# A change to a kernel

A Trainium2 kernel in raw Bass. Each change is traced through the code before it is run; then its result is given, and at the end why.

## The inputs

From the reference program:

~~~python
D_MODEL = 1024
BATCH = 1
SEQ = 512
DEPTH = 2
CHUNK = 64
N_MIXERS = 2
N_A = (DEPTH + 1) // 2
N_B = DEPTH // 2
D_RNN = D_MODEL
RG_BLOCKS = 4
RG_BW = D_RNN // RG_BLOCKS
CONV_W = 4
RG_C = 8.0
SB_HEADS = 16
SB_HEAD_DIM = D_MODEL // SB_HEADS
Q_BLOCK = 128
D_FF = int(math.ceil(8 * D_MODEL / 3 / 256) * 256)
RMS_EPS = 1e-6
DEPTH_2 = 1
GRID_W = 64
HEAD_DIM = 64
NA_HEADS = 8
NA_KH_MAX = 8
NA_KW = 16
NA_QBLK = 16
NA_BAND = 2 * NA_KW
NA_W = NA_HEADS * HEAD_DIM
GQA_HEADS = 8
GQA_KV_HEADS = 2
GQA_QBLK = 128
ROPE_THETA = 10000.0
GQA_Q_W = GQA_HEADS * HEAD_DIM
GQA_KV_W = GQA_KV_HEADS * HEAD_DIM
MEM_TOKENS = 256
MEM_HEADS = 4
MEM_HEAD_DIM = 128
MEM_W = MEM_HEADS * MEM_HEAD_DIM
N_BRANCH = 3
BRANCH_WIDTH = 512
GATE_W = N_BRANCH * D_MODEL
IN_W = 3 * NA_W + GQA_Q_W + 2 * GQA_KV_W + MEM_W + GATE_W
N_EXPERTS = 16
EC_CAPACITY_FACTOR = 2
D_FF_EXPERT = 1024
LN_EPS = 1e-5
DN_ALPHA = (2 * DEPTH_2) ** 0.25
DN_BETA = (8 * DEPTH_2) ** -0.25
NEG_INF = -1e30
def setup_inputs(seed=0):
    out = dict(first_inputs(seed))
    for name, value in second_inputs(seed + 1).items():
        if name != "x":
            out[name + "_2"] = value
    return out
def setup_inputs(seed=0):
    import zlib
    import numpy as np
    out = dict(_drawn_inputs(seed))
    spreads = {}
    factors = {'norm_mix_g': 2.92,
     'a_b_r': 8.0,
     'a_b_i': 8.0,
     'b_gate_2': 8.0,
     'na_rpb_2': 29.273,
     'gqa_q_gain_2': 8.0,
     'gqa_k_gain_2': 8.0,
     'ln2_b_2': 2.75}
    for name, (base, spread) in spreads.items():
        noise = np.random.default_rng([zlib.crc32(name.encode()), seed]).standard_normal(out[name].shape)
        drawn = base * np.exp(spread * noise) if base else spread * noise
        out[name] = __import__('jax').numpy.asarray(drawn.astype(out[name].dtype))
    for name, factor in factors.items():
        out[name] = (out[name] * factor).astype(out[name].dtype)
    return out
~~~

## The kernel

This version passes the check below. Parts that the changes do not touch are left out, as marked.

~~~python
import math
from collections import namedtuple
from contextlib import ExitStack
import numpy as np
import concourse.bass as bass
from concourse import mybir
F = mybir.dt.float32
R = mybir.dt.float32r
B16 = mybir.dt.bfloat16
ALU = mybir.AluOpType
ACT = mybir.ActivationFunctionType
AX = mybir.AxisListType
T = 512
D = 1024
DC = 8
# ... lines 16 to 20 left out
NRAW = 6
# ... lines 22 to 38 left out
NVEC = _at
# ... lines 40 to 50 left out
class Signal:
    def __init__(self, sem, known, step=1):
        self.sem, self.known, self.step, self.n, self.at = sem, known, step, 0, {}
    def did(self, *event):
        self.n += self.step
        self.at[event] = self.n
        return self.sem, self.step
    def also(self, *event):
        self.at[event] = self.n
# ... lines 60 to 63 left out
class Order:
    def __init__(self):
        self.steps, self.units, self.groups = [], [], {}
        self.bank, self.before = {}, {}
        self.free, self.freed = list(range(8)), {}
    def add(self, *step):
        self.steps.append(step)
    def claim(self, *key):
        b = self.free.pop(0)
        self.bank[key], self.before[key] = b, self.freed.get(b)
    def release(self, key, signal, *event):
        b = self.bank[key]
        assert b not in self.free
        self.freed[b] = (signal, event)
        self.free.append(b)
# ... lines 79 to 83 left out
    def group(self, key, units, rhs, fresh=False, n=T, k0=0):
        parts = [u if isinstance(u, Part) else Part(self.unit(*u), 0, u[2], True) for u in units]
# ... lines 86 to 96 left out
    def lin(self, key, units, rhs, fresh=False, n=T, k0=0):
        self.group(key, units, rhs, fresh, n, k0)
        self.tiles(key, 0, self.groups[key].total)
    def lin_steps(self, key, units, rhs, done, fresh=False, n=T, size=4):
# ... lines 101 to 116 left out
def rglru_order(o):
# ... lines 118 to 145 left out
    def out(c, last):
        key = ("out", 0, c, "last") if last else ("out", 0, c)
        add_x(o, key, c)
        if last or c > 3:
            o.add("high", 1, c)
            o.add("low", 1, c)
# ... lines 152 to 154 left out
    halves = [("win", (8, slice(None), slice(4 * i, 4 * i + 4)), 4) for i in range(2)]
# ... lines 156 to 256 left out
    for half in range(2):
# ... lines 258 to 274 left out
def sb_order(o):
    def project():
        for c in range(DC):
            for i in range(3):
                def done(c=c, i=i):
# ... lines 280 to 289 left out
        for c in range(0, DC, 2):
            def done(c=c):
# ... lines 292 to 330 left out
        o.freed[b] = ("soft", ("t", DC - 1, b // 3))
# ... lines 332 to 344 left out
def mixer2_order(o):
# ... lines 346 to 359 left out
        o.bank[key], o.before[key] = b, obank[b]
# ... lines 361 to 366 left out
    def gate(g, d, size=4):
        def done():
# ... lines 369 to 372 left out
    def branch(g, d, size=4):
        def done():
# ... lines 375 to 382 left out
    def mem_query(h):
        def done():
# ... lines 385 to 443 left out
    def rope(name, tile, size=4):
        def done():
# ... lines 446 to 459 left out
    def values_gq():
        def done():
# ... lines 462 to 511 left out
    def na_pair(c):
        def project():
            for i, name in enumerate(("nq", "nk", "nv")):
                def done(name=name):
# ... lines 516 to 574 left out
        o.freed[b] = obank[b]
# ... lines 576 to 580 left out
    for tb in range(4):
        for h in range(2):
            o.claim("mix", tb, h)
    o.add("residual")
    us = []
    for k in range(DC):
        us.append(o.unit("w2o", (slice(None), slice(None), k), 8))
        o.add("split", us[k] + AHEAD)
        if k < 5:
            o.add("mix", k, us[k], range(4))
    return us
def experts_order(o, us):
    def block(tb, *between):
        for k in range(5, DC):
            o.add("mix", k, us[k], (tb,))
# ... lines 596 to 602 stand in the diff
    def turned(tb):
        def run():
            for h in range(2):
                o.claim("xt", tb, h)
# ... lines 607 to 610 left out
    def logits(tb, a=0, b=DC):
# ... lines 612 to 616 left out
    o.claim("lg")
# ... lines 618 to 624 left out
    o.claim("warm")
    o.add("affinity")
    o.release(("lg",), "route", "lg")
    o.claim("aft")
    o.add("turn_af")
    o.add("warm", 50)
    o.release(("warm",), "ex", "warm")
    o.add("topk")
    o.release(("aft",), "route", "out", 0)
    o.claim("wkt")
    o.claim("pos")
# ... lines 636 to 638 left out
    def gather(q, d):
        o.claim("ga", q, d)
        o.add("gather", q, d)
        o.release(("ga", q, d), "xs", q, d)
    def scatter(i, *tbs):
        for tb in tbs:
            for h in range(2):
                o.claim("sc", i, tb, h)
                o.add("scatter", i, tb, h)
                o.release(("sc", i, tb, h), "xup", "sc", i, tb, h)
    def back(c):
        if c == 0:
            o.add("ident")
        if c:
            o.claim("xb", c - 1)
            o.add("back_turn", c - 1)
            o.release(("xb", c - 1), "xup", "back", c - 1)
        if c < DC:
# ... lines 657 to 666 stand in the diff
            o.claim("h", i, n)
        if i == 0:
            o.add("one_hot", 0)
            gather(0, 0)
            gather(0, 1)
        for k in range(8):
            if i % 2 and i < 7:
                gather(q + 1, k)
            o.add("up", i, k)
            if i == 0 and k + 2 < 8:
                gather(0, k + 2)
            if i == 7 and 1 <= k < 5:
# ... lines 679 to 685 stand in the diff
            back(DC)
        for n in range(2):
            o.add("silu", i, n)
            o.release(("h", i, n), "silu", i, n)
# ... lines 690 to 692 left out
        elif i < 7:
            scatter(i - 1, *range(4))
        if i % 2 == 0:
            o.claim("gw", q)
            o.add("slot_gates", q)
            o.release(("gw", q), "xs", "gw", q)
            for j in range(2):
                o.claim("gt", "e", q, j)
# ... lines 701 to 704 left out
        for half in range(2):
            o.claim("ht", i, half)
            o.add("h_turn", i, half)
# ... lines 708 to 745 stand in the diff
    ffn_order(o, 0, 2)
    sb_order(o)
    ffn_order(o, 1, 4)
# ... lines 749 to 752 left out
def program(nc, I, OUT, plan, stop=None):
    o = whole_order()
    S = {}
    with ExitStack() as ctx:
# ... lines 757 to 761 left out
        PS = ctx.enter_context(nc.psum_tensor("PS", [128, 8, 512], F))
        X = sb("X", [128, DC, T])
        V = sb("V", [128, NVEC])
        C = sb("C", [128, NCST])
        LC = sb("LC", [128, 16])
# ... lines 767 to 769 left out
        SM = sb("SM", [128, 16])
# ... lines 771 to 778 left out
        RAW = [sb(f"RAW{i}", [128, 1024], F, dense) for i in range(NRAW)]
# ... lines 780 to 839 left out
        NV, BI = [None] * 2, [None] * 2
# ... lines 841 to 857 left out
        XF = sb("XF", [128, 4, D], F, pa)
        pa.close()
        XL = sb("XL", [128, 4, D], R, px)
        early = [sb(f"SL{i}", [128, 2048], F, px) for i in range(3)]
        XH = sb("XH", [128, 4, D], R, px)
# ... lines 863 to 869 left out
        GT = [sb("GT0", [128, T], R, px), None]
# ... lines 871 to 874 left out
        HT = sb("HT", [128, DC, 128], F, px)
# ... lines 876 to 886 left out
        SL = early + late + once + x_slots
        assert CST["bones"] + 2048 <= CST["iota"] and len(early) == NEARLY and len(SL) == NRING + len(ONCE)
        BN = sb("BN", [128, 4, 2, 6], F, px)
# ... lines 890 to 893 left out
        IR = sb("IR", [128, 128], R, px)
        px.close()
        d_vec, d_cst, d_out = signal("d_vec", 16), signal("d_cst", 16), signal("d_out", 16)
# ... lines 897 to 901 left out
        lin, red, att, tr, ex = (signal(n) for n in ("lin", "red", "att", "tr", "ex"))
        whs, hi, sq, root, gate, soft, prob, turn, silu, yout, xnat, lnx = (signal(n) for n in (
            "whs", "hi", "sq", "root", "gate", "soft", "prob", "turn", "silu", "yout", "xnat", "lnx"))
        wlo, summed, lo, rsv, scaled, conv, xup, turned, stick, smax, masked, gated, roped, route, xs, mul, ln = (
# ... lines 906 to 908 left out
        def vec(n, i=0):
            return V[:, VEC[n] + i:VEC[n] + i + 1]
        def cst(n, a=0, w=128):
            return C[:, CST[n] + a:CST[n] + a + w]
        ident, ones, bones, anti = cst("ident"), cst("ones"), cst("bones"), cst("anti")
# ... lines 914 to 922 left out
        def rows(tb, h):
            return X[:, 4 * h:4 * h + 4, 128 * tb:128 * tb + 128]
        def bank(*key):
            return PS[:, o.bank[key], :]
# ... lines 927 to 934 left out
        def freed(*key):
            name, event = o.before[key]
            return S[name](*event)
        def slot(i):
            if i in ONCE:
                return NRING + ONCE.index(i)
            return (i - sum(j < i for j in ONCE)) % NRING
        loads, last_in = [], {}
# ... lines 943 to 952 stand in the diff
                if u == 2:
                    e.wait_ge(*d_x[2]())
                if u >= NRAW:
                    e.wait_ge(*wlo("u", u - NRAW))
                src = I[name][idx]
                if name in ("wbo", "w2o") and len(idx) == 3 and isinstance(idx[2], int):
                    src = src.rearrange("c p n -> p c n")
                elif name == "wout" and isinstance(idx[0], slice):
                    src = src.rearrange("c p a n -> p c a n")
                dst = RAW[u % NRAW][:, 0:nt * 128]
# ... lines 963 to 969 stand in the diff
                elif i == 7:
                    e.wait_ge(*lo("g", DC - 1))
                elif i == NEARLY - 1:
                    e.wait_ge(*gated("upto"))
                elif i == NEARLY:
                    e.wait_ge(*lin("mix", 3, 1))
                elif i == ONCE[2]:
                    e.wait_ge(*ex("lg", 3))
# ... lines 978 to 989 stand in the diff
            for i in range(2):
                e.memset(XB[i][:, 0:4], 0.0).then_inc(*pool.did("pad", i))
            for kind, *a in o.steps:
# ... lines 993 to 1006 left out
                elif kind == "m2_consts":
                    e.wait_ge(*xup("d", 1, 1, DC - 1))
                    e.dma_start(MF, I["mem"]).then_inc(*d_mem.did())
                elif kind == "na_bias":
# ... lines 1011 to 1017 left out
                    for p in range(2):
                        for r in range(8):
                            src = bass.AP(I["rpb"].tensor, (2 * c + p) * 465 + 31 * r, [[1, 16], [31, 8], [1, 48]])
                            dst = BI[c % 2][16 * r:16 * r + 16, p, :].rearrange("i (a w) -> i a w", a=8)
                            e.dma_start(dst, src).then_inc(*d_bias[c % 2].did(c, p, r))
                elif kind == "na_mask":
                    c, cb = a
                    f = BAND[cb] - 16 * cb + 16
                    if c:
                        e.wait_ge(*tr("nt", c - 1, cb))
# ... lines 1028 to 1037 left out
                elif kind == "x_turn":
                    tb, = a
                    e.wait_ge(*tr("xt", tb, 1))
                    e.wait_ge(*hi("xh", tb))
                    e.tensor_tensor(XL[:, tb, :], XF[:, tb, :], XH[:, tb, :].bitcast(F), ALU.subtract).then_inc(
# ... lines 1043 to 1076 left out
        def act_program(e):
            for c in range(DC):
                e.dma_start(X[:, c, :], I["x"][:, c, :]).then_inc(*d_x[c].did())
            for kind, *a in o.steps:
# ... lines 1081 to 1106 left out
                elif kind == "taps":
# ... lines 1108 to 1112 left out
                    e.activation(XC[s][:, :], XB[p][:, 4:T + 4], ACT.Identity, bias=vec("cb", c),
                                 scale=vec("cw", 24 + c)).then_inc(*gate.did("tap", c))
# ... lines 1115 to 1128 left out
                elif kind == "sigmoid":
# ... lines 1130 to 1133 left out
                    e.activation(RI[p][:, w, :], bank("ri", n, p, w), ACT.Sigmoid,
                                 bias=vec(("br", "bi")[w], 2 * n + p)).then_inc(*gate.did("ri", n, p, w))
# ... lines 1136 to 1165 left out
                elif kind == "swiglu":
                    l, half, f = a
# ... lines 1168 to 1197 left out
                elif kind == "gate2":
# ... lines 1199 to 1201 left out
                    e.activation(G, G, ACT.Tanh, bias=HB[:, 8 * g + d:8 * g + d + 1], scale=0.5).then_inc(*gate.did("g", g, d))
# ... lines 1203 to 1219 left out
                elif kind == "rope_b":
                    name, = a
                    e.wait_ge(*red("rope", name))
                    e.activation(ST[:, :], bank("rope_n", name), ACT.Sqrt, bias=vec("eps", 0), scale=1.0 / 64).then_inc(
                        *root.did("rope", name))
                elif kind == "gqa_score":
# ... lines 1226 to 1228 left out
                    for y in range(2):
                        if 4 * c + u >= 2:
                            e.wait_ge(*tr("gt2", *divmod(4 * c + u - 2, 4), y))
                        e.activation(PG[2 * k + y][:, :], bank("gs", c, u, y), ACT.Exp, bias=SM[:, 8 * k + 2 + y:8 * k + 3 + y],
                                     scale=0.125, accum_out=SM[:, 8 * k + 4 + y:8 * k + 5 + y]).then_inc(
# ... lines 1234 to 1245 left out
                elif kind == "na_score":
# ... lines 1247 to 1249 left out
                    for y in range(2):
                        e.activation(BM[u][:, y, :], BM[u][:, y, :], ACT.Exp, bias=SM[:, 8 * k + 2 + y:8 * k + 3 + y],
# ... lines 1252 to 1263 left out
                        e.activation(by_row(YP[0][:, 0, c, :]), by_column(bank("no", c)), ACT.Copy).then_inc(*hi.did("b", c))
                elif kind == "merged":
                    d, = a
# ... lines 1267 to 1273 stand in the diff
                elif kind == "norm":
                    n, tb = a
# ... lines 1276 to 1282 stand in the diff
                    tb, = a
                    e.wait_ge(*tr("xt", tb, 0))
                    e.activation(rows(tb, 0), bank("xt", tb, 0).rearrange("p (c t) -> p c t", c=4), ACT.Copy).then_inc(
                        *xnat.did(tb))
                    e.wait_ge(*ln("x", 0, tb))
                    if tb == 0:
                        e.wait_ge(*wlo("u", nu - 1))
                    e.activation(XH[:, tb, :], XF[:, tb, :], ACT.Copy).then_inc(*hi.did("xh", tb))
# ... lines 1291 to 1293 left out
                elif kind == "silu":
                    i, n = a
                    e.wait_ge(*ex("h", i))
                    if i:
                        e.wait_ge(*tr("ht", i - 1, n))
                    if i == NBACK:
                        e.wait_ge(*tr("xb", DC - 2 + n))
                    e.activation(HG[:, 512 * n:512 * n + 512], bank("h", i, n), ACT.Silu).then_inc(*silu.did(i, n))
                elif kind == "scatter_t":
                    q, j = a
                    if q:
                        e.wait_ge(*ex("sc", 2 * (q - 1) + j, 3, 1))
                    e.wait_ge(*tr("gt", "e", q, j))
                    e.activation(GT[j][:, :], bank("gt", "e", q, j), ACT.Copy).then_inc(*turn.did("gt", q, j))
                elif kind == "h_turn":
                    i, half = a
# ... lines 1310 to 1316 stand in the diff
                    e.activation(YOH[:, 512 * n:512 * n + 512], bank("y", i, n), ACT.Copy, scale=GA[:, i:i + 1]).then_inc(
                        *hi.did("y2", i, n))
                elif kind == "ident":
                    e.activation(IR[:, :], ident, ACT.Copy).then_inc(*hi.did("ident"))
                elif kind == "back":
                    c, = a
                    e.wait_ge(*ex("xr", c))
                    e.wait_ge(*(tr("xb", c - 2) if c >= 2 else tr("ht", NBACK - 1, 1)))
                    if c == 0:
                        e.wait_ge(*xs("alpha"))
                    e.activation(HG[:, 512 * (c % 2):512 * (c % 2) + 512], bank("xr", c), ACT.Identity,
                                 bias=LC[:, 8 + c:9 + c], scale=LC[:, c:c + 1]).then_inc(*back.did(c))
                elif kind == "halves":
                    tb, = a
                    for h in range(2):
# ... lines 1332 to 1342 stand in the diff
            e.wait_ge(*whs("u", u))
            e.tensor_tensor(wl, raw, wh.bitcast(F), ALU.subtract).then_inc(*wlo.did("u", u))
        def dve_low(e, dst, src, high, *event):
            e.wait_ge(*hi(*event))
            e.tensor_tensor(dst, src, high.bitcast(F), ALU.subtract).then_inc(*lo.did(*event))
        def dve_scaled(e, dst, src, done, event, m=1.0, r=None):
            r = RS[:, 0:T] if r is None else r
            e.wait_ge(*lin(*done))
            if m == 1.0:
                e.tensor_tensor(dst, src, r, ALU.mult).then_inc(*scaled.did(*event))
            else:
                e.scalar_tensor_tensor(out=dst, in0=src, scalar=m, in1=r, op0=ALU.mult, op1=ALU.mult).then_inc(
                    *scaled.did(*event))
        def dve_softmax_max(e, key, Sc, k, scale):
            m, nm = SM[:, 4 * k:4 * k + 1], SM[:, 4 * k + 1:4 * k + 2]
            if Sc is not None:
                e.wait_ge(*att(*key))
                e.tensor_reduce(m, Sc, AX.X, ALU.max).then_inc(*masked.did(*key))
            e.wait_ge(*masked(*key))
            e.tensor_scalar(nm, m, -scale, None, ALU.mult).then_inc(*smax.did("m", *key))
# ... lines 1363 to 1368 left out
        def dve_program(e):
            for kind, *a in o.steps:
# ... lines 1371 to 1454 left out
                elif kind == "swiglu":
                    l, half, f = a
# ... lines 1457 to 1464 left out
                    e.tensor_copy(IB[:, 0:128], ident).then_inc(*stick.did("ident"))
# ... lines 1466 to 1594 left out
                elif kind == "gqa_score":
                    c, u = a
                    k = 8 * (u % 2)
                    for y in range(2):
                        if y == 0:
                            e.wait_ge(*att("gs", c, u))
                        e.tensor_reduce(SM[:, k + y:k + y + 1], bank("gs", c, u, y), AX.X, ALU.max).then_inc(
# ... lines 1602 to 1624 left out
                elif kind == "nv":
                    c, = a
                    if c:
                        e.wait_ge(*tr("nvn", c - 1, 1))
                    e.wait_ge(*lin(*o.last(("nv", c))))
# ... lines 1630 to 1649 left out
                        e.tensor_scalar(BM[u][:, y, :], BM[u][:, y, :], SM[:, k + 6 + y:k + 7 + y], None,
                                        ALU.mult).then_inc(*smax.did("p", "ns", c, u, y))
                elif kind == "na_values":
                    c, u = a
# ... lines 1654 to 1663 stand in the diff
                    n, tb = a
                    r = SD[:, 1, tb:tb + 1]
                    e.wait_ge(*lnx("sd", n, tb))
                    e.reciprocal(r, SD[:, 0, tb:tb + 1]).then_inc(*ln.did("rs", n, tb))
# ... lines 1668 to 1674 stand in the diff
                elif kind == "x_turn":
                    tb, = a
                    e.wait_ge(*tr("xt", tb, 1))
                    e.tensor_copy(rows(tb, 1), bank("xt", tb, 1).rearrange("p (c t) -> p c t", c=4)).then_inc(
                        *route.did("xt", tb))
                elif kind == "affinity":
                    lg = AF[:, :].rearrange("p (a e) -> p a e", a=4)
                    m4, bc = SM[:, 0:4], SM[:, 0:4].unsqueeze(2).to_broadcast([128, 4, 16])
                    e.wait_ge(*ex("lg", 3))
# ... lines 1684 to 1686 left out
                    e.tensor_reduce(m4, lg, AX.X, ALU.max).then_inc(*route.did("max"))
# ... lines 1688 to 1690 left out
                    e.tensor_reduce(m4, lg, AX.X, ALU.add).then_inc(*route.did("sum"))
                    e.wait_ge(*route("sum"))
# ... lines 1693 to 1695 left out
                elif kind == "topk":
                    e.wait_ge(*tr("aft"))
# ... lines 1698 to 1705 left out
                elif kind == "upto":
                    e.wait_ge(*wlo("u", nu - 1))
                    e.tensor_tensor(UT[:, 0:128], ident, cst("tri"), ALU.is_ge).then_inc(*gated.did("upto", "tri"))
                    e.tensor_copy(UT[:, 128:256], ones).then_inc(*gated.did("upto"))
                elif kind == "places":
                    e.wait_ge(*tr("wkt"))
                    e.tensor_scalar(CH[:, :], bank("wkt")[:, 0:64], 0.0, None, ALU.is_lt).then_inc(*route.did("chosen"))
                    e.wait_ge(*ex("pos"))
# ... lines 1714 to 1717 left out
                elif kind == "one_hot":
                    q, = a
                    if q:
                        e.wait_ge(*tr("gt", "e", q - 1, 1))
# ... lines 1722 to 1724 left out
                    parts = (slice(0, 4),) if q else (slice(0, 2), slice(2, 4))
# ... lines 1726 to 1729 left out
                elif kind == "gather":
                    q, d = a
                    e.wait_ge(*ex("ga", q, d))
                    if q:
                        e.wait_ge(*ex("w", 12 * (2 * q - 1) + d))
# ... lines 1735 to 1741 left out
                elif kind == "slot_gates":
                    q, = a
                    e.wait_ge(*ex("gw", q))
# ... lines 1745 to 1750 left out
                elif kind == "back_turn":
                    c, = a
                    e.wait_ge(*tr("xb", c))
                    e.tensor_tensor(X[:, c, :], X[:, c, :], bank("xb", c), ALU.add).then_inc(*xup.did("back", c))
                elif kind == "scatter" and a[0] < 7:
                    i, tb, h = a
                    y, new = rows(tb, h), bank("sc", i, tb, h).rearrange("p (c t) -> p c t", c=4)
                    e.wait_ge(*ex("sc", i, tb, h))
                    if i == NBACK - 1 and tb + h == 0:
                        e.wait_ge(*xup("back", DC - 1))
                    if i == 0:
                        e.tensor_copy(y, new).then_inc(*xup.did("sc", i, tb, h))
                    else:
                        e.tensor_tensor(y, y, new, ALU.add).then_inc(*xup.did("sc", i, tb, h))
                elif kind == "y_out":
                    i, n = a
                    e.wait_ge(*hi("y2", i, n))
                    e.scalar_tensor_tensor(out=YOL[:, 512 * n:512 * n + 512], in0=bank("y", i, n), scalar=GA[:, i:i + 1],
                                           in1=YOH[:, 512 * n:512 * n + 512].bitcast(F), op0=ALU.mult,
                                           op1=ALU.subtract).then_inc(*lo.did("y2", i, n))
                elif kind == "halves":
                    tb, = a
                    for h in range(2):
# ... lines 1774 to 1784 stand in the diff
            for u, first, nt, ends in g.units:
                wh, wl = WH[u % NSPL], WL[u % NSPL]
                for t in range(nt):
                    if k0 <= k < k1:
# ... lines 1789 to 1793 left out
                        w = slice(128 * (first + t), 128 * (first + t) + 128)
# ... lines 1795 to 1797 left out
                        if t == nt - 1 and ends:
                            m.then_inc(*lin.did("u", u))
                            if k == g.total - 1:
                                lin.also("g", *key)
                        elif k == g.total - 1:
                            m.then_inc(*lin.did("g", *key))
                    k += 1
        def pe_operand(e, g, key, k):
            if g.rhs == "h":
                if g.fresh:
                    e.wait_ge(*lo("h", {"x": 0, "g": 1 + 2 * key[1], "qkv": 2, "qm": 4}[key[0]], k))
                return HH[:, k, :], HL[:, k, :]
            if g.rhs == "y":
                if g.fresh:
                    e.wait_ge(*lo("y", k))
                return YH[:, k, :], YL[:, k, :]
            if g.rhs == "o":
                if g.fresh:
                    e.wait_ge(*lo("o", k))
                return OH[:, k, :], OL[:, k, :]
            if g.rhs == "mem":
                if g.fresh:
                    e.wait_ge(*lo("mem", k))
                return MMH[:, k, :], MML[:, k, :]
            if g.rhs == "g":
                if g.fresh:
                    e.wait_ge(*lo("g", k))
                return GH[:, k, :], GL[:, k, :]
            kind, l, *half = g.rhs if len(g.rhs) > 2 else (*g.rhs, None)
            if kind == "m":
                if g.fresh:
                    e.wait_ge(*lo("m", l, half[0], k))
                return MH[l][:, k, :], ML[l][:, k, :]
            if g.fresh:
                e.wait_ge(*lo("b", 4 * l + k))
            return YP[l % 2][:, 0, k, :], YP[l % 2][:, 1, k, :]
        def pe_turn(e, key, parts):
            for j, src in enumerate(parts):
                m = e.transpose(bank(*key)[:, 128 * j:128 * j + 128], src, ident)
                if j == len(parts) - 1:
                    m.then_inc(*tr.did(*key))
        def pe_program(e):
            for kind, *a in o.steps:
# ... lines 1841 to 2048 left out
                elif kind == "mix":
# ... lines 2050 to 2054 left out
                    for tb in tbs:
                        xh, xl = (G[:, k, 128 * tb:128 * tb + 128] for G in (GH, GL))
                        for h in range(2):
                            out, cols = bank("mix", tb, h), slice(512 * h, 512 * h + 512)
# ... lines 2059 to 2098 left out
                elif kind == "places":
# ... lines 2100 to 2111 left out
                    m.then_inc(*ex.did("pos"))
                elif kind == "gather":
                    q, d = a
                    e.wait_ge(*freed("ga", q, d))
                    if d == 0:
                        e.wait_ge(*(xs("hot", q) if q else xs("hot", 0, "half")))
                    for tb in range(4):
# ... lines 2119 to 2122 left out
                        cols = slice(128 * d, 128 * d + 128)
                        e.matmul(bank("ga", q, d)[:, 0:256], XH[:, tb, cols], PE[:, tb, :], start=tb == 0, stop=False)
                        m = e.matmul(bank("ga", q, d)[:, 0:256], XL[:, tb, cols], PE[:, tb, :], start=False, stop=tb == 3)
                    m.then_inc(*ex.did("ga", q, d))
                elif kind == "up":
# ... lines 2128 to 2133 left out
                    l0 = 24 * i + 2 * k
                    e.wait_ge(*d_slot[slot(l0)](l0))
                    e.wait_ge(*d_slot[slot(l0 + 1)](l0 + 1))
                    for n in range(4):
                        for e2 in range(2):
                            x0 = (2 * (i % 2) + e2) * 64
                            m = e.matmul(bank("h", i, n)[64 * e2:64 * e2 + 64, :], XS[:, k, x0:x0 + 64],
                                         SL[slot(l0 + e2)][:, 512 * n:512 * n + 512], start=k == 0, stop=k == 7)
                    m.then_inc(*ex.did("w", 12 * i + k))
                    if k == 7:
                        ex.also("h", i)
                elif kind == "slot_gates":
                    q, = a
                    e.wait_ge(*freed("gw", q))
                    for j in range(2):
                        for tb in range(4):
                            for e2 in range(2):
                                s0, col = (2 * j + e2) * 64, 16 * tb + 4 * q + 2 * j + e2
                                m = e.matmul(bank("gw", q)[64 * e2:64 * e2 + 64, j:j + 1], PE[:, tb, s0:s0 + 64].bitcast(F),
                                             AF[:, col:col + 1], start=tb == 0, stop=tb == 3, skip_group_check=True)
                    m.then_inc(*ex.did("gw", q))
# ... lines 2155 to 2158 left out
                elif kind == "h_turn":
                    i, half = a
                    e.wait_ge(*freed("ht", i, half))
                    e.wait_ge(*mul(i, half))
                    pe_turn(e, ("ht", i, half), [HG[:, 512 * half + 128 * j:512 * half + 128 * j + 128] for j in range(4)])
                elif kind == "down":
                    i, k = a
                    if k == 0:
                        e.wait_ge(*turn("ht", i, 1))
                        for n in range(2):
                            e.wait_ge(*freed("y", i, n))
# ... lines 2170 to 2184 stand in the diff
                        e.wait_ge(*lo("y2", i, h))
                        e.wait_ge(*turn("gt", i // 2, i % 2))
                    if i < 7:
                        out = bank("sc", i, tb, h)
                        e.wait_ge(*freed("sc", i, tb, h))
                    else:
                        out = bank("fin", tb, h)
                    hot, cols = GT[i % 2][:, 128 * tb:128 * tb + 128], slice(512 * h, 512 * h + 512)
                    e.matmul(out, hot, YOH[:, cols], start=i < 7, stop=False, skip_group_check=True)
                    e.matmul(out, hot, YOL[:, cols], start=False, stop=True, skip_group_check=True).then_inc(
                        *ex.did("sc", i, tb, h))
                elif kind == "back":
                    c, = a
                    e.wait_ge(*freed("xr", c))
                    if c == 0:
                        e.wait_ge(*hi("ident"))
                    for tb in range(4):
                        out, cols = bank("xr", c)[:, 128 * tb:128 * tb + 128], slice(128 * c, 128 * c + 128)
                        e.matmul(out, XH[:, tb, cols], IR[:, :], start=True, stop=False, skip_group_check=True)
                        m = e.matmul(out, XL[:, tb, cols], IR[:, :], start=False, stop=True, skip_group_check=True)
                    m.then_inc(*ex.did("xr", c))
                elif kind == "back_turn":
                    c, = a
                    e.wait_ge(*freed("xb", c))
# ... lines 2209 to 2230 stand in the diff
            block.scalar(act_program)
            block.vector(dve_program)
            block.tensor(pe_program)
    return {name: s.at for name, s in S.items()}
def _consts():
# ... lines 2236 to 2239 left out
    put("ident", np.eye(128, dtype=np.float32))
# ... lines 2241 to 2250 left out
    half = 32
    inv = (np.float32(10000.0) ** (-np.arange(0, half, 2, dtype=np.float32) / np.float32(half))).astype(np.float32)
# ... lines 2253 to 2256 left out
    for n, cb in enumerate((0, 1, 3)):
# ... lines 2258 to 2268 left out
def _layout(a):
    f = {k: np.asarray(v) for k, v in a.items()}
    col = lambda v: np.ascontiguousarray(v.reshape(-1, 128).T)
    vec = np.zeros((128, NVEC), np.float32)
# ... lines 2273 to 2341 left out
~~~

## The check

Each version is built for the chip and then run in the instruction-level simulator with its race detector on. The run must end, and the outputs must be finite and agree with the reference within bounds. A version can fail by a data race, a semaphore race, a deadlock, NaN or inf, wrong values, a read of memory that it has not written, or a refusal by the build. The simulator fills memory that was never written with NaN and refuses most reads of bytes that still belong to an earlier tile. The race detector takes semaphore waits and drains, with what follows from them, as order. Queue order serves between TensorE's matmuls and transposes, except in the row-tile case below; on another engine it does not order a compute instruction's write after an earlier compute instruction's read, whatever the distance. It also counts as data races, when nothing orders them, two engines on one PSUM bank and 32-partition quadrant, reads included; two matmuls from different row tiles of one tiling mode into one bank and quadrant; and two Pool instructions in which different Q7 cores both read or both write the same 16 partitions, the cores being counted from each operand's start partition. A wait on an engine's compute instruction covers its earlier compute instructions. Most reads of SBUF or PSUM bytes last written under another tensor's name are refused, padding included.

## Change 1, to the kernel above

~~~diff
--- before.py
+++ after.py
@@ -596,7 +596,8 @@
             for f, a in between:
                 if a == k:
                     f()
-        o.add("stat", 0, tb)
+        for h in range(2):
+            o.add("stat", 0, tb, h)
         o.add("norm", 0, tb)
         for h in range(2):
             o.release(("mix", tb, h), *(("lnx", "x", 0, tb), ("ln", "x", 0, tb))[h])
@@ -657,10 +658,10 @@
             o.claim("xr", c)
             o.add("back", c)
             o.release(("xr", c), "back", c)
-    def carry(tb):
-        for h in range(2):
+    def carry(tb, *halves):
+        for h in halves:
             o.claim("fin", tb, h)
-        o.add("carry", tb)
+            o.add("carry", tb, h)
     for i in range(8):
         q = i // 2
         for n in range(4):
@@ -679,7 +680,7 @@
                 scatter(6, k - 1)
                 o.add("halves", k - 1)
             elif i == 7 and k >= 5 and k < 7:
-                carry(k - 5)
+                carry(k - 5, 0, 1)
             elif i == NBACK:
                 back(k)
         if i == NBACK:
@@ -708,38 +709,49 @@
             o.release(("ht", i, half), "turn", "ht", i, half)
         for n in range(2):
             o.claim("y", i, n)
+        def y_out(n):
+            o.add("y_out", i, n)
+            o.release(("y", i, n), "lo", "y2", i, n)
         for k in range(4):
             o.add("down", i, k)
-            if i == 7 and k == 3:
-                carry(2)
-        for n in range(2):
-            o.add("y_out", i, n)
-            o.release(("y", i, n), "lo", "y2", i, n)
-    for tb in range(4):
-        for h in range(2):
-            o.add("scatter", 7, tb, h)
-        if tb == 1:
-            carry(3)
-    def out_turned(tb):
-        done = 2 * tb + 2
-        for c in (2 * tb, 2 * tb + 1):
-            o.claim("ot", c)
-        for c in range(done):
-            for b in range(tb + 1):
-                if b == tb or c >= 2 * tb:
-                    o.add("out_turn", c, b)
-            if tb == 3:
-                o.add("out", c)
+            if i == 7 and k == 1:
+                carry(2, 0, 1)
+                y_out(0)
+            elif i == 7 and k == 2:
+                carry(3, 0)
+                for tb in range(4):
+                    o.add("scatter", 7, tb, 0)
+                    o.add("stat", 1, tb, 0)
+            elif k == 3:
+                if i < 7:
+                    y_out(0)
+                y_out(1)
+    for tb in range(3):
+        o.add("scatter", 7, tb, 1)
+    carry(3, 1)
+    o.add("scatter", 7, 3, 1)
     def normed(tb):
         o.add("norm", 1, tb)
         o.release(("fin", tb, 0), "lnx", "x", 1, tb)
-        o.release(("fin", tb, 1), *(("lnx", "x", 1, tb, 1) if tb < 3 else ("ln", "x", 1, tb)))
-        out_turned(tb)
+        o.release(("fin", tb, 1), *(("lnx", "x", 1, tb, 1) if tb % 2 == 0 else ("ln", "x", 1, tb)))
+        for c in range(0, DC, 2):
+            if tb % 2 == c // 4:
+                o.claim("ot", tb // 2, c)
+            if c < 4:
+                o.add("out_turn", tb, c)
+            elif tb % 2:
+                o.add("out_turn", tb - 1, c)
+                o.add("out_turn", tb, c)
+    def out(half):
+        for c in range(0, DC, 2):
+            o.add("out", half, c)
     for tb in range(4):
-        o.add("stat", 1, tb)
+        o.add("stat", 1, tb, 1)
         if tb:
             normed(tb - 1)
+    out(0)
     normed(3)
+    out(1)
 def whole_order():
     o = Order()
     rglru_order(o)
@@ -943,10 +955,14 @@
         for i in range(8):
             for k in range(8):
                 for e2 in range(2):
-                    loads.append((I["wgu"][2 * i + e2, 128 * k:128 * k + 128, :], False))
+                    loads.append((I["wgu"][2 * i + e2, 128 * k:128 * k + 128, :], 1))
             for k in range(4):
                 for e2 in range(2):
-                    loads.append((I["wdn"][2 * i + e2, 256 * k:256 * k + 256, :].rearrange("(a p) n -> p a n", p=128), True))
+                    if i < 7:
+                        loads.append((I["wdn"][2 * i + e2, 256 * k:256 * k + 256, :].rearrange("(a p) n -> p a n", p=128), 2))
+                    else:
+                        half, r = 512 * (k // 2), 512 * (k % 2)
+                        loads.append((I["wdn"][2 * i + e2, r:r + 512, half:half + 512].rearrange("(a p) n -> p a n", p=128), 4))
         def sp_program(e):
             e.dma_start(V[:, :], I["vec"]).then_inc(*d_vec.did())
             for u, (name, idx, nt) in enumerate(units):
@@ -963,7 +979,7 @@
                 dst = (dst.rearrange("p (c a b) -> p c a b", c=4, a=2) if name == "wout" and isinstance(idx[0], slice)
                        else dst.rearrange("p (a b) -> p a b", a=nt))
                 e.dma_start(dst, src).then_inc(*d_raw[u % NRAW].did(u))
-            for i, (src, two) in enumerate(loads):
+            for i, (src, parts) in enumerate(loads):
                 j = slot(i)
                 if i == 0:
                     e.wait_ge(*lin(*o.last(("br", 0, DC - 1))))
@@ -978,12 +994,16 @@
                 if j in last_in:
                     e.wait_ge(*ex("w", last_in[j] // 2))
                 last_in[j] = i
-                dst = SL[j][:, :].rearrange("p (a n) -> p a n", a=2) if two else SL[j][:, :]
+                dst = SL[j][:, :].rearrange("p (a n) -> p a n", a=parts) if parts > 1 else SL[j][:, :]
                 e.dma_start(dst, src).then_inc(*d_slot[j].did(i))
-            for c in range(DC):
-                e.wait_ge(*(lnx("out", c) if c % 2 == 0 else ln("out", c)))
-                e.dma_start(OUT[c], X[:, c, :]).then_inc(*d_out.did(c))
-            e.wait_ge(*d_out(DC - 1))
+            for half in range(2):
+                t = slice(256 * half, 256 * half + 256)
+                for c in range(0, DC, 2):
+                    e.wait_ge(*lnx("out", half, c))
+                    e.wait_ge(*ln("out", half, c + 1))
+                    e.dma_start(OUT[c:c + 2, :, t].rearrange("c p n -> p c n"), X[:, c:c + 2, t]).then_inc(
+                        *d_out.did(half, c))
+            e.wait_ge(*d_out(1, DC - 2))
         def pool_program(e):
             e.memset(WM[:, :].bitcast(F), 1.0).then_inc(*pool.did("warm"))
             e.memset(ON[:, :], 1.0).then_inc(*pool.did("ones"))
@@ -1267,7 +1287,9 @@
                     e.wait_ge(*gated("acc", d))
                     e.activation(GH[:, d, :], ACC[:, d, :], ACT.Copy, scale=0.5).then_inc(*hi.did("g", d))
                 elif kind == "stat":
-                    n, tb = a
+                    n, tb, h = a
+                    if h == 0:
+                        continue
                     e.wait_ge(*ln("var", n, tb))
                     e.activation(SD[:, 0, tb:tb + 1], MV[:, tb, 1:2], ACT.Sqrt, bias=vec("eps", 1)).then_inc(
                         *lnx.did("sd", n, tb))
@@ -1276,7 +1298,7 @@
                     e.wait_ge(*ln("shift", n, tb))
                     e.activation(XF[:, tb, 0:512], bank(("mix", "fin")[n], tb, 0), ACT.Identity,
                                  bias=SD[:, 2, tb:tb + 1], scale=SD[:, 1, tb:tb + 1]).then_inc(*lnx.did("x", n, tb))
-                    if n and tb < 3:
+                    if n and tb % 2 == 0:
                         e.activation(XF[:, tb, 512:1024], bank("fin", tb, 1), ACT.Identity, bias=SD[:, 2, tb:tb + 1],
                                      scale=SD[:, 1, tb:tb + 1]).then_inc(*lnx.did("x", 1, tb, 1))
                 elif kind == "x_turn":
@@ -1310,7 +1332,7 @@
                     act_turn(e, ("ht", i, half), HT[:, 4 * half:4 * half + 4, :], 4)
                 elif kind == "y_out":
                     i, n = a
-                    e.wait_ge(*ex("y", i))
+                    e.wait_ge(*ex("y", i, n))
                     e.wait_ge(*xs("gw", i // 2))
                     if i:
                         e.wait_ge(*ex("sc", i - 1, 3, 1))
@@ -1332,11 +1354,11 @@
                         e.wait_ge(*xup("sc", 6, tb, h))
                         e.activation(XH[:, tb, 512 * h:512 * h + 512].rearrange("p (c t) -> p c t", c=4), rows(tb, h),
                                      ACT.Copy).then_inc(*hi.did("sum", tb, h))
-                elif kind == "out" and a[0] % 2 == 0:
-                    c, = a
-                    e.wait_ge(*tr("ot", c))
-                    e.activation(X[:, c, :], bank("ot", c), ACT.Identity, bias=vec("l2b", c), scale=vec("l2g", c)).then_inc(
-                        *lnx.did("out", c))
+                elif kind == "out":
+                    half, c = a
+                    e.wait_ge(*tr("ot", half, c))
+                    e.activation(X[:, c, 256 * half:256 * half + 256], bank("ot", half, c)[:, 0:256], ACT.Identity,
+                                 bias=vec("l2b", c), scale=vec("l2g", c)).then_inc(*lnx.did("out", half, c))
         def dve_split(e, u):
             n = units[u][2] * 128
             wh, wl, raw = WH[u % NSPL][:, 0:n], WL[u % NSPL][:, 0:n], RAW[u % NRAW][:, 0:n]
@@ -1654,10 +1676,11 @@
                     if u == 3:
                         dve_low(e, by_row(YP[0][:, 1, c, :]), by_column(bank("no", c)), by_row(YP[0][:, 0, c, :]), "b", c)
                 elif kind == "stat":
-                    n, tb = a
-                    for h in range(2):
-                        e.wait_ge(*(ex("sc", 7, tb, h) if n else lin("mix", tb, h)))
-                        e.bn_stats(BN[:, tb, h, :], bank(("mix", "fin")[n], tb, h)).then_inc(*ln.did("stat", n, tb, h))
+                    n, tb, h = a
+                    e.wait_ge(*(ex("sc", 7, tb, h) if n else lin("mix", tb, h)))
+                    e.bn_stats(BN[:, tb, h, :], bank(("mix", "fin")[n], tb, h)).then_inc(*ln.did("stat", n, tb, h))
+                    if h == 0:
+                        continue
                     e.wait_ge(*ln("stat", n, tb, 1))
                     e.bn_aggr(MV[:, tb, :], BN[:, tb, :, :]).then_inc(*ln.did("var", n, tb))
                 elif kind == "norm":
@@ -1668,7 +1691,7 @@
                     e.wait_ge(*ln("rs", n, tb))
                     e.tensor_scalar(SD[:, 2, tb:tb + 1], MV[:, tb, 0:1], r, -1.0, ALU.mult, ALU.mult).then_inc(
                         *ln.did("shift", n, tb))
-                    if n == 0 or tb == 3:
+                    if n == 0 or tb % 2:
                         e.wait_ge(*ln("shift", n, tb))
                         e.tensor_scalar(XF[:, tb, 512:1024], bank(("mix", "fin")[n], tb, 1), r, SD[:, 2, tb:tb + 1],
                                         ALU.mult, ALU.add).then_inc(*ln.did("x", n, tb))
@@ -1774,11 +1797,12 @@
                         half = slice(512 * h, 512 * h + 512)
                         dve_low(e, XL[:, tb, half].rearrange("p (c t) -> p c t", c=4), rows(tb, h),
                                 XH[:, tb, half].rearrange("p (c t) -> p c t", c=4), "sum", tb, h)
-                elif kind == "out" and a[0] % 2:
-                    c, = a
-                    e.wait_ge(*tr("ot", c))
-                    e.tensor_scalar(X[:, c, :], bank("ot", c), vec("l2g", c), vec("l2b", c), ALU.mult, ALU.add).then_inc(
-                        *ln.did("out", c))
+                elif kind == "out":
+                    half, c = a
+                    e.wait_ge(*tr("ot", half, c))
+                    e.tensor_scalar(X[:, c + 1, 256 * half:256 * half + 256], bank("ot", half, c)[:, 256:512],
+                                    vec("l2g", c + 1), vec("l2b", c + 1), ALU.mult, ALU.add).then_inc(
+                        *ln.did("out", half, c + 1))
         def pe_tiles(e, key, k0, k1):
             g, k = o.groups[key], 0
             out = bank(*key)[:, 0:g.n]
@@ -2170,15 +2194,19 @@
                     l0 = 24 * i + 16 + 2 * k
                     e.wait_ge(*d_slot[slot(l0)](l0))
                     e.wait_ge(*d_slot[slot(l0 + 1)](l0 + 1))
-                    for f in range(2):
-                        for n in range(2):
-                            for e2 in range(2):
-                                m = e.matmul(bank("y", i, n)[64 * e2:64 * e2 + 64, :], HT[:, 2 * k + f, 64 * e2:64 * e2 + 64],
-                                             SL[slot(l0 + e2)][:, 1024 * f + 512 * n:1024 * f + 512 * n + 512],
-                                             start=k + f == 0, stop=k == 3 and f == 1)
+                    parts = [(2 * k + f, n, 1024 * f + 512 * n) for f in range(2) for n in range(2)]
+                    if i == 7:
+                        parts = [(4 * (k % 2) + f, k // 2, 512 * f) for f in range(4)]
+                    for r, n, f in parts:
+                        for e2 in range(2):
+                            m = e.matmul(bank("y", i, n)[64 * e2:64 * e2 + 64, :], HT[:, r, 64 * e2:64 * e2 + 64],
+                                         SL[slot(l0 + e2)][:, f:f + 512], start=r == 0, stop=r == 7)
                     m.then_inc(*ex.did("w", 12 * i + 8 + k))
-                    if k == 3:
-                        ex.also("y", i)
+                    if i == 7 and k % 2:
+                        ex.also("y", i, k // 2)
+                    elif k == 3:
+                        ex.also("y", i, 0)
+                        ex.also("y", i, 1)
                 elif kind == "scatter":
                     i, tb, h = a
                     if tb == 0:
@@ -2209,22 +2237,23 @@
                     e.wait_ge(*back(c))
                     pe_turn(e, ("xb", c), [HG[:, 512 * (c % 2) + 128 * tb:512 * (c % 2) + 128 * tb + 128] for tb in range(4)])
                 elif kind == "carry":
-                    tb, = a
-                    for h in range(2):
-                        out, cols = bank("fin", tb, h), slice(512 * h, 512 * h + 512)
-                        e.wait_ge(*freed("fin", tb, h))
-                        e.wait_ge(*lo("sum", tb, h))
-                        e.matmul(out, IR[:, :], XH[:, tb, cols], start=True, stop=False, skip_group_check=True)
-                        e.matmul(out, IR[:, :], XL[:, tb, cols], start=False, stop=False, skip_group_check=True)
+                    tb, h = a
+                    out, cols = bank("fin", tb, h), slice(512 * h, 512 * h + 512)
+                    e.wait_ge(*freed("fin", tb, h))
+                    e.wait_ge(*lo("sum", tb, h))
+                    e.matmul(out, IR[:, :], XH[:, tb, cols], start=True, stop=False, skip_group_check=True)
+                    e.matmul(out, IR[:, :], XL[:, tb, cols], start=False, stop=False, skip_group_check=True)
                 elif kind == "out_turn":
-                    c, tb = a
-                    new = max(tb, c // 2)
-                    e.wait_ge(*(lnx("x", 1, new) if c < 4 else ln("x", 1, new) if new == 3 else lnx("x", 1, new, 1)))
-                    if c // 2 == tb or tb == 0:
-                        e.wait_ge(*freed("ot", c))
-                    m = e.transpose(bank("ot", c)[:, 128 * tb:128 * tb + 128], XF[:, tb, 128 * c:128 * c + 128], ident)
-                    if tb == 3:
-                        m.then_inc(*tr.did("ot", c))
+                    tb, c = a
+                    e.wait_ge(*(lnx("x", 1, tb) if c < 4 else ln("x", 1, tb) if tb % 2 else lnx("x", 1, tb, 1)))
+                    if tb % 2 == 0:
+                        e.wait_ge(*freed("ot", tb // 2, c))
+                    for y in range(2):
+                        f = 256 * y + 128 * (tb % 2)
+                        m = e.transpose(bank("ot", tb // 2, c)[:, f:f + 128],
+                                        XF[:, tb, 128 * (c + y):128 * (c + y) + 128], ident)
+                    if tb % 2:
+                        m.then_inc(*tr.did("ot", tb // 2, c))
         with nc.Block() as block:
             block.sync(sp_program)
             block.gpsimd(pool_program)
~~~

### Trace

1. The diff, hunk by hunk.
- `experts_order`, block: "stat" becomes one step per half, for n=0.
- `carry(tb, *halves)`: claims a "fin" bank and adds a step per half; the calls at i=7, k=5,6 ask for both halves.
- Tail of i=7: `y_out(0)` moves to k=1, carry(2) to k=1, carry(3,0) and the h=0 scatters and stats to k=2. Carry(3,1) comes after three h=1 scatters. "ot" banks are keyed (half, c) with c even, so two chunks share a bank.
- `loads`: the second field becomes a part count; for i=7 `wdn` is cut by output half.
- sp: the slot view uses `parts`; output goes in eight DMAs of two chunks by 256 columns on `d_out`.
- ACT: stat skips h=0, norm takes the second half for even tb, y_out waits on `ex("y", i, n)`, "out" reads columns 0:256 of an ot bank.
- DVE: stat per half, norm's second half for odd tb, "out" reads columns 256:512 of an ot bank.
- PE: down's tile order for i=7, carry per half, out_turn writes two chunks.

2. Stat for n=0. DVE waits `lin("mix", tb, h)`, writes `BN[:, tb, h, :]`, and on h=0 does `continue`. On h=1 it waits `ln("stat", n, tb, 1)`, which covers the h=0 bn_stats because a wait on an engine's compute instruction covers its earlier compute instructions. ACT skips h=0 and waits `ln("var", n, tb)`. In both programs the `elif` chain ends with "out", so `continue` skips nothing. Same events, same order: closed.

3. Does the bank pool run dry in i=7? Printed claims: four h banks plus fin(0,*) and fin(1,*) at k=5,6 make 8. Silu releases two h banks; lines 690 to 692, where the other two would go, are left out, as are 701 to 704. The old code fitted fin(2,*) beside both y banks, so four banks are free before y is claimed.
- y takes two, two are left; carry(2,0,1) at k=1 takes both, 0 left.
- `y_out(0)` releases y0, and carry(3,0) at k=2 takes it.
- `y_out(1)` at k=3 releases y1, and carry(3,1) takes it.
Eight fin banks are then held. normed(0) releases two and claims ot(0,0), ot(0,2). normed(1) claims ot(0,4), ot(0,6); normed(2) ot(1,0), ot(1,2); normed(3) ot(1,4), ot(1,6). Each claim follows a release, so `self.free.pop(0)` never meets an empty list here.

4. Loads and down at i=7. Each load takes rows r:r+512 and 512 columns, so `(a p) n -> p a n` gives [128, 4, 512], matching the slot's 2048 columns at a=4. For k=0: r=0..3, n=0, slot columns 512*f. For k=1: r=4..7, n=0, stop at r=7. For k=2,3 the same with n=1. HT chunk r meets weight row block r, and start comes at r=0 in each bank. `ex.also("y", 7, 0)` is set at k=1 and `("y", 7, 1)` at k=3. For i<7 both are set at k=3, after n=0 and n=1 finish. Values agree.

5. Is there a cycle around the early `y_out(0)`? PE runs down(7,0), down(7,1), carry(2,*), down(7,2), carry(3,0). Carry(3,0) waits `lo("y2", 7, 0)` if it holds y0's bank. That needs ACT's and DVE's y_out(7,0), which wait for `ex("y", 7, 0)`, already signalled by down(7,1), for `xs("gw", 3)`, and for `ex("sc", 6, 3, 1)`, issued at k=4 of "up". `lo("sum", 3, h)` comes from halves(3) at the same k. No cycle. DVE reads the y bank after `hi("y2", i, n)`, so ACT and DVE do not meet there. y_out(1) writes YOH columns 512:1024 while the h=0 scatters read 0:512: disjoint.

6. Scatter onto fin. For i=7 `start=i < 7` is False, so each matmul adds to what carry put there. Carry (start=True) precedes scatter in every bank: (3,0) at k=2 before its scatter, (3,1) before `o.add("scatter", 7, 3, 1)`. Each half's tb=0 scatter waits `lo("y2", i, h)`, and the later tb follow it in PE order. Closed.

7. Late stats and norm. DVE does stat(1,0..3,0), then y_out(1), then stat(1,0,1) onwards. PE issues the h=0 scatters before down(7,3), so DVE's waits are met before ACT needs `ex("y", 7, 1)`. For tb=1 and 3, DVE writes `XF[:, tb, 512:1024]` from fin(tb,1) and ACT reads fin(tb,0): different banks. The release event matches: lnx for even tb, ln for odd. Closed.

8. out_turn. For ot(0,0): tb=0 writes columns 0:128 (chunk 0) and 256:384 (chunk 1); tb=1 writes 128:256 and 384:512, then signals `tr("ot", 0, 0)`. The freed wait comes on the tb%2==0 call, the first into each bank. For c=4, out_turn(0,4) waits `lnx("x", 1, 0, 1)` and out_turn(1,4) waits `ln("x", 1, 1)`. Layout and order hold; chunk c lies in 0:256 and chunk c+1 in 256:512.

9. The readers of those banks. ACT: `e.wait_ge(*tr("ot", half, c))`, then activation from `bank("ot", half, c)[:, 0:256]`. DVE: `e.wait_ge(*tr("ot", half, c))`, then tensor_scalar from `bank("ot", half, c)[:, 256:512]`. Question: does anything order these two reads of one bank? At out(0), c=0, both wait on the same PE event. ACT increments `lnx("out", 0, 0)` and DVE `ln("out", 0, 1)`; only the sync queue waits on these, before its DMA. ACT's branch has no wait on DVE and DVE's none on ACT; both branches are printed whole. Both operands span 128 partitions, hence all four quadrants.
The columns are disjoint, but the Trainium skill's PSUM page says a collision is by bank × quadrant, two reads included, even at disjoint columns of the bank. The check counts that as a data race. The old code gave each chunk its own bank, even ones to ACT and odd ones to DVE. The pair repeats for c=2,4,6 and for half 1: eight unordered pairs. The suspicion stands.

10. The remaining output path. `X[:, c:c+2, t]` is [128, 2, 256] and the OUT view, rearranged to p c n, has the same shape. The DMA waits for both writers, and the last wait on `d_out(1, DC - 2)` asks for the full count of all eight DMAs. X was last read by halves, ordered through `lo("sum", ...)` and carry. Nothing fails here.

11. Weighing. Bank claims, load shapes, waits and values all close, so the build and the numbers hold as far as the printed lines show. The one fault is in the last stage: ACT and DVE read the same ot bank and quadrants after one shared wait. It holds on every schedule, since no path of waits separates the two, and no earlier fault competes with it. The forecast is a data race through a PSUM bank conflict, met first at out(0), c=0.

Verdict before the run: it fails with a data race (chance of passing: 3 in 100).

### Result

The version failed with a data race.

~~~text
PsumBankConflict: PSUM bank conflict (core 0): Activation READ(PS) and the earlier DVE READ(PS) both use PSUM bank 5, partitions 0-31, and nothing orders them: the earlier instruction is DVE instruction #1486 and engine Activation is only synchronized with DVE instructions through #1485.
Prior Instruction I-6585 : DVE TensorScalarPtr wait:S[s_tr]>=144 out=[dt.float32@X_set+512:[[4096, 128], [1, 256]]] in=[dt.float32@PS_set+2816:[[4096, 128], [1, 256]], dt.float32@V_set+147:[[164, 128], [1, 1]], dt.float32@V_set+155:[[164, 128], [1, 1]]] op0=AluOpType.mult reverse0=False op1=AluOpType.add reverse1=False apply_transpose=False is_tensor_scalar_addr=False is_scalar_tensor_tensor=False is_tensor_tensor_scan=False negate_second_output=False  update:S[s_ln]++1
Current Instruction I-3644 : ACT Activation wait:S[s_tr]>=144 out=[dt.float32@X_set:[[4096, 128], [1, 256]]] in=[dt.float32@PS_set+2560:[[4096, 128], [1, 256]], dt.float32@V_set+154:[[164, 128], [1, 1]], dt.float32@V_set+146:[[164, 128], [1, 1]], 0] func=ActivationFunctionType.Identity  update:S[s_lnx]++1
~~~

## Trying a fix

Step 9 found this fault. The prior read is DVE #1486, PS_set+2816, which is 5·512+256; the current ACT read is PS_set+2560, bank 5's start. Both wait only for s_tr>=144. A repair must order the engines: DVE's "out" should also wait for `lnx("out", half, c)`, covering all eight pairs.

~~~diff
--- before.py
+++ after.py
@@ -1801,4 +1801,5 @@
                     half, c = a
                     e.wait_ge(*tr("ot", half, c))
+                    e.wait_ge(*lnx("out", half, c))
                     e.tensor_scalar(X[:, c + 1, 256 * half:256 * half + 256], bank("ot", half, c)[:, 256:512],
                                     vec("l2g", c + 1), vec("l2b", c + 1), ALU.mult, ALU.add).then_inc(
~~~

ACT reads each "ot" bank first, and DVE reads it only after that ACT instruction has completed. ACT's "out" waits only on PE, and its later norm(1, 3) waits on DVE steps that need only ACT's earlier out(0), so no cycle arises. No bank or buffer is added, and the next ACT read uses another bank. The remaining risk is a second fault that this message hid; the other "fin" and "y" readers appear ordered. Chance of passing: 91 in 100.

The patched version passed the check.

The run confirms that ordering DVE's read after ACT's clears the race in the simulator; the patched version was not run on a chip. The patch cures the fault for all eight pairs and gives up the overlap of the two reads of a bank. The sync queue's own wait on `lnx("out", half, c)` is now redundant. The forecast's "need only ACT's earlier out(0)" is false: DVE's norm also has `e.wait_ge(*lnx("sd", n, tb))`, signalled earlier by ACT's stat, so the order still has no cycle. Its "A repair must order the engines" is too strict: letting one engine read both parts of each "ot" bank would also remove the conflict.

## Why change 1 failed

The deciding rule, stated by the check and the Trainium skill's PSUM page, is that two engines on one bank and quadrant conflict when nothing orders them, reads included, even at disjoint columns. Before the change each chunk had a bank with one reader.

The same fault could give wrong output on a chip: the PSUM page measured ScalarE and VectorE reads of one bank and quadrant raising `PSUM_COLLISION` and mostly returning wrong data when they overlap. This kernel was not run on a chip.

The trace in hindsight. The forecast was right, and for the true cause. Step 9 decided it, and its count of eight pairs recounts as 2 halves × 4 even chunks. Step 3 did not see all the lines that free banks; it inferred four free banks before y is claimed from the old code, which passed with `fin(2,*)` held beside both y banks. The patched version keeps every claim, load, down order and scatter that steps 3 to 8 closed, and it passed, which settles those doubts for the simulator only.

To carry over. When a change packs two results into one PSUM bank, check which engines evacuate the two parts: ScalarE and VectorE reading disjoint columns of the same bank and quadrant after the same wait can still collide. Let one engine read both parts, order the two reads, or keep them in different banks or quadrants.
